# A change to a kernel

A Trainium2 kernel in Tile. Each change is traced through the code before it is run; then its result is given, and at the end why.

## The inputs

From the reference program:

~~~python
D_MODEL = 1024
BATCH = 1
SEQ = 1024
DEPTH = 1
DEC_BATCH = 8
DEC_SEQ = 16
PAST_LEN = 512
CHUNK = 64
Q_BLOCK = 128
H_G = 4
DK_G = 64
DV_G = 128
GATE_RANK = 16
GATE_TAU = 16.0
H_D = 4
DH_D = 64
DV_D = 2 * DH_D
D_FF = 2816
EPS = 1e-6
IN_SPLITS = (H_G * DK_G, H_G * DK_G, H_G * DV_G, GATE_RANK, H_G * DV_G,
             H_D * 2 * DH_D, H_D * 2 * DH_D, H_D * DV_D)
D_IN = H_G * DK_G * 2 + H_G * DV_G * 2 + GATE_RANK + H_D * 2 * DH_D * 2 + H_D * DV_D
MIX_WIDTH = H_G * DV_G + H_D * DV_D
kernel_name = "hybrid_gla_diffattn_streaming_step"
_drawn_inputs = setup_inputs
def setup_inputs(seed: int = 0) -> dict:
    key = jax.random.key(seed)
    ks = iter(jax.random.split(key, 40))
    nrm = lambda shape, scale: jax.random.normal(next(ks), shape, jnp.float32) * scale
    gain = lambda n: 1.0 + nrm((DEPTH, n), 0.05)
    return {
        "x_prompt": nrm((BATCH, SEQ, D_MODEL), 1.0),
        "x_sample": nrm((DEC_BATCH, DEC_SEQ, D_MODEL), 1.0),
        "state_gla": nrm((DEPTH, DEC_BATCH, H_G, DK_G, DV_G), 0.1),
        "cache_diff_k": nrm((DEPTH, DEC_BATCH, PAST_LEN, H_D, 2 * DH_D), 1.0),
        "cache_diff_v": nrm((DEPTH, DEC_BATCH, PAST_LEN, H_D, DV_D), 1.0),
        "w_in": nrm((DEPTH, D_MODEL, D_IN), D_MODEL ** -0.5),
        "w_gate_a2": nrm((DEPTH, GATE_RANK, H_G * DK_G), GATE_RANK ** -0.5),
        "b_gate_a": nrm((DEPTH, H_G * DK_G), 0.1),
        "gla_norm_g": gain(DV_G),
        "lambda_q1": nrm((DEPTH, DH_D), 0.1),
        "lambda_k1": nrm((DEPTH, DH_D), 0.1),
        "lambda_q2": nrm((DEPTH, DH_D), 0.1),
        "lambda_k2": nrm((DEPTH, DH_D), 0.1),
        "diff_norm_g": gain(DV_D),
        "w_out": nrm((DEPTH, MIX_WIDTH, D_MODEL), MIX_WIDTH ** -0.5),
        "mix_pre_g": gain(D_MODEL),
        "mix_post_g": gain(D_MODEL),
        "ffn1_pre_g": gain(D_MODEL),
        "ffn1_post_g": gain(D_MODEL),
        "ffn1_w_gate": nrm((DEPTH, D_MODEL, D_FF), D_MODEL ** -0.5),
        "ffn1_w_up": nrm((DEPTH, D_MODEL, D_FF), D_MODEL ** -0.5),
        "ffn1_w_down": nrm((DEPTH, D_FF, D_MODEL), D_FF ** -0.5),
        "ffn2_pre_g": gain(D_MODEL),
        "ffn2_post_g": gain(D_MODEL),
        "ffn2_w_gate": nrm((DEPTH, D_MODEL, D_FF), D_MODEL ** -0.5),
        "ffn2_w_up": nrm((DEPTH, D_MODEL, D_FF), D_MODEL ** -0.5),
        "ffn2_w_down": nrm((DEPTH, D_FF, D_MODEL), D_FF ** -0.5),
    }
def setup_inputs(seed=0):
    import zlib
    import numpy as np
    out = dict(_drawn_inputs(seed))
    spreads = {}
    factors = {}
    for name, (base, spread) in spreads.items():
        noise = np.random.default_rng([zlib.crc32(name.encode()), seed]).standard_normal(out[name].shape)
        drawn = base * np.exp(spread * noise) if base else spread * noise
        out[name] = __import__('jax').numpy.asarray(drawn.astype(out[name].dtype))
    for name, factor in factors.items():
        out[name] = (out[name] * factor).astype(out[name].dtype)
    return out
~~~

## The kernel

This version passes the check below. Parts that the changes do not touch are left out, as marked.

~~~python
from contextlib import ExitStack
import numpy as np
import concourse.bacc as _bacc
import concourse.bass as bass
import concourse.tile as tile
from concourse import bass_utils, mybir
from concourse.masks import make_identity
F32 = mybir.dt.float32
R = mybir.dt.float32r
U32 = mybir.dt.uint32
AF = mybir.ActivationFunctionType
ALU = mybir.AluOpType
AX = mybir.AxisListType
PSUM = bass.MemoryType.PSUM
D = 1024
FF = 2816
NJ = FF // 128
NT = 9
NTOK = NT * 128
SEQ = 1024
# ... lines 21 to 23 left out
EPS = 1e-6
NEG = -3e38
C_GQ, C_GK, C_GV, C_GR, C_GG, C_DQ, C_DK, C_DV = 0, 256, 512, 1024, 1040, 1552, 2064, 2576
def build(tc, nc, i, o, part="all"):
    st = ExitStack()
    pool = lambda name, bufs=1, es=st, **k: es.enter_context(
        tc.tile_pool(name=name, bufs=bufs, reuse_waits="tile", **k))
    dma = nc.sync.dma_start
    V, A, G, T = nc.vector, nc.scalar, nc.gpsimd, nc.tensor
    cst = pool("cst")
    sm = pool("sm", 4)
    gb = hp = xt = rawp = wp = pst = None
    sections = {}
    def open_mid():
        nonlocal gb, xt, rawp, wp
        e = sections["mid"] = ExitStack()
# ... lines 40 to 42 left out
        xt = pool("xt", 2, e)
    def open_right(mixer):
        nonlocal hp
        if "right" in sections:
            sections["right"].close()
        e = sections["right"] = ExitStack()
        if mixer:
            hp = e.enter_context(tc.tile_pool(name="hp", bufs=3, side="right", reuse_waits="tile"))
        else:
            return e.enter_context(tc.tile_pool(name="hf", bufs=1, side="right", reuse_waits="tile"))
    idt = cst.tile([128, 128], F32, name="idt")
    make_identity(nc, idt)
    nh = cst.tile([128, 4], F32, name="nh")
    G.memset(nh, -0.5)
    x1_d = tc.dram_tile((NTOK, D), F32, name="x1_d")
    x2_d = tc.dram_tile((NTOK, D), F32, name="x2_d")
    zt_d = tc.dram_tile((768, NTOK), F32, name="zt_d")
    pk_d = tc.dram_tile((NTOK, D), F32, name="pk_d")
    zv_d = tc.dram_tile((NTOK, 512), F32, name="zv_d")
    zg_d = tc.dram_tile((NTOK, 512), F32, name="zg_d")
    dq_d = tc.dram_tile((512, NTOK), F32, name="dq_d")
# ... lines 64 to 70 stand in the diff
    ys_o = o["y_sample"].rearrange("b s d -> (b s) d")
    rows = lambda ap, t: ap[t * 128:(t + 1) * 128, :]
    x_in = lambda t: rows(xp, t) if t < 8 else xs
    y_out = lambda t: rows(yp_o, t) if t < 8 else ys_o
    def gain(name):
        g = gb.tile([128, D], F32, name="gain")
        dma(out=g, in_=i[name].rearrange("l d -> (l d)").partition_broadcast(128))
        return g
    def rsq(ss, n, div=1.0, w=1):
        r = sm.tile([128, w], F32, name=f"r{w}")
# ... lines 81 to 92 stand in the diff
        A.copy(hi, src)
        V.tensor_tensor(out=lo, in0=src, in1=hi.bitcast(F32), op=ALU.subtract)
    def transposed(src, hi, lo, c0, nk, cols, banks=None):
        for q in range(0, nk, 4):
            pt = (banks or spare)()
            for k in range(4):
# ... lines 99 to 108 stand in the diff
    def postnorm(y, x, g, div, eng=None, junk=None):
        _, ss = sumsq(y, junk)
        r = rsq(ss, D, div)
        (eng or G).tensor_tensor(out=y, in0=y, in1=g, op=ALU.mult)
        V.scalar_tensor_tensor(out=y, in0=y, scalar=r, in1=x, op0=ALU.mult, op1=ALU.add)
    def load_x(src):
        x = xt.tile([128, D], F32, name="x")
        dma(out=x, in_=src)
        return x
    def new_h():
        return (hp.tile([128, 8, 384], R, name="hhi"), hp.tile([128, 8, 384], R, name="hlo"))
    def weight(src, p=None, eng=None):
        p = p or wp
        k, c = src.shape[1], src.shape[2]
        rw = rawp.tile([128, 1024], F32, name="rw")
        hi = p.tile([128, 1024], R, name="whi")
        lo = p.tile([128, 1024], R, name="wlo")
        v = lambda a: a[:, :k * c].rearrange("p (k c) -> p k c", k=k)
        dma(out=v(rw), in_=src)
        A.copy(hi[:, :k * c], rw[:, :k * c])
        (eng or V).tensor_tensor(out=lo[:, :k * c], in0=rw[:, :k * c], in1=hi.bitcast(F32)[:, :k * c], op=ALU.subtract)
        return v(hi), v(lo)
    def mm3(ps, a, b, first, last):
        T.matmul(ps, a[0], b[0], start=first, stop=False)
        T.matmul(ps, a[0], b[1], start=False, stop=False)
        T.matmul(ps, a[1], b[0], start=False, stop=last)
    def two(pair, *sl):
        return pair[0][sl], pair[1][sl]
    ALL = slice(None)
    tok = lambda t: slice(t * 128, t * 128 + 128)
    HT = 576
    def new_hc(p, names):
        return {a: (p.tile([128, 4, HT], R, name=a + "h"), p.tile([128, 4, HT], R, name=a + "l")) for a in names}
    def hc_part(pair, src, p, bank):
        w = 128 if p < 4 else 64
        pt = bank()
        for k in range(4):
# ... lines 146 to 159 stand in the diff
        wg, wu = kj(n + "_w_gate"), kj(n + "_w_up")
        wd = i[n + "_w_down"].rearrange("l (j p) d -> (l j) p d", p=128)
# ... lines 162 to 168 stand in the diff
            A.copy(hi, src)
            V.tensor_tensor(out=lo, in0=src, in1=hi.bitcast(F32), op=ALU.subtract)
        def wide(src):
            hi, lo = (fw.tile([128, 1024], R, name="w") for _ in range(2))
            split_w(src, hi, lo)
            return hi, lo
        def half(pair, c):
            return [x[:, c * 512:c * 512 + 512].rearrange("p (k c) -> p k c", k=4) for x in pair]
        rd = {}
        def load(j, cm):
            rg, ru = (fr.tile([128, 1024], F32, name="rw") for _ in range(2))
            for r, s in ((rg, wg), (ru, wu)):
                dma(out=r.rearrange("p (k c) -> p k c", k=8), in_=s[j])
            rd[j] = fr.tile([128, 1024], F32, name="rw")
            dma(out=rd[j], in_=wd[j])
            lo_, hi_ = slice(0, 512), slice(512, 1024)
            s12, s34 = (cm.tile([128, 1024], F32, name="cm") for _ in range(2))
            a1 = wide(rg)
            G.tensor_tensor(out=s12[:, lo_], in0=ru[:, lo_], in1=ru[:, hi_], op=ALU.add)
            G.tensor_tensor(out=s12[:, hi_], in0=s12[:, lo_], in1=rg[:, lo_], op=ALU.subtract)
            w12 = wide(s12)
            G.tensor_tensor(out=s34[:, lo_], in0=rg[:, lo_], in1=ru[:, lo_], op=ALU.subtract)
            G.tensor_tensor(out=s34[:, hi_], in0=rg[:, hi_], in1=s12[:, hi_], op=ALU.subtract)
            w34 = wide(s34)
            a22 = fw.tile([128, 1024], R, name="w")
            split_w(ru[:, hi_], a22[:, lo_], a22[:, hi_])
            W = {1: half(a1, 0), 2: half(a1, 1), 5: half(w12, 0), 6: half(w12, 1), 7: half(w34, 0), 3: half(w34, 1),
                 4: [a22[:, s].rearrange("p (k c) -> p k c", k=4) for s in (lo_, hi_)]}
            W["d"] = wide(rd[j])
            if j % 2:
                e, o_, m = rd.pop(j - 1), rd.pop(j), j // 2
                t12, t34 = (cm.tile([128, 1024], F32, name="cm") for _ in range(2))
                sub = lambda out, x, y: G.tensor_tensor(out=out, in0=x, in1=y, op=ALU.subtract)
                sub(t12[:, lo_], e[:, hi_], e[:, lo_])
                sub(t12[:, hi_], o_[:, hi_], t12[:, lo_])
                sub(t34[:, lo_], o_[:, hi_], e[:, hi_])
                sub(t34[:, hi_], o_[:, lo_], t12[:, hi_])
                for t_, pl in ((t12, slice(0, 2)), (t34, slice(2, 5, 2))):
# ... lines 207 to 212 stand in the diff
                cs = slice(s * 288, s * 288 + 288)
                for k in range(4):
                    for a, b in ((0, 0), (0, 1), (1, 0)):
                        T.matmul(ps[:, s, :288], A_[a][:, k], B_[b][:, k, cs], start=first and k == 0 and (a, b) == (0, 0),
                                 stop=k == 3 and a == 1, skip_group_check=not first)
        def gate_up(W, g, tm):
            bank = lambda: pb.tile([128, 2, 512], F32, name="b")
            buf = lambda nm: tm.tile([128, 2, 288], F32, name=nm)
            v = lambda ps: ps[:, :, :288]
            gv = lambda a: g[:, a].rearrange("p (s c) -> p s c", s=2)
            add = lambda x, ps: V.tensor_tensor(out=x, in0=x, in1=v(ps), op=ALU.add)
            X = bank()
            product(X, W[1], Hc["b11"], True)
            c11 = buf("c11")
            A.copy(c11, v(X))
            Y = bank()
            product(Y, W[2], Hc["b21"], True)
            add(c11, Y)
            A.activation(c11, c11, AF.Silu)
            product(X, W[6], Hc["t2"], False)
            c12 = buf("c12")
            A.copy(c12, v(X))
            Y = bank()
            product(Y, W[5], Hc["t1"], True)
            c22 = buf("c22")
            A.copy(c22, v(Y))
            product(X, W[7], Hc["t3"], False)
            add(c22, X)
            product(Y, W[3], Hc["b22"], False)
            add(c12, Y)
            A.activation(c12, c12, AF.Silu)
            product(X, W[4], Hc["t4"], False)
            V.tensor_tensor(out=gv(0), in0=c11, in1=v(X), op=ALU.mult)
            G.tensor_tensor(out=gv(1), in0=c12, in1=c22, op=ALU.mult)
        def sample_down(j, g, W, gs):
            hi, lo = (gs.tile([128, 2, 64], R, name=nm) for nm in ("gh", "gl"))
            split_t(hi, lo, g[:, :, 512:])
            if j == 0:
                acc.extend(pa.tile([128, 512], F32, name="pa") for _ in range(2))
            for h in range(2):
                cs = slice(h * 512, h * 512 + 512)
                for a, b in ((0, 0), (0, 1), (1, 0)):
                    T.matmul(acc[h], (hi, lo)[a].rearrange("p a c -> p (a c)"), W["d"][b][:, cs],
                             start=j == 0 and (a, b) == (0, 0), stop=j == NJ - 1 and a == 1)
        def g_sums(m, e, o_, cm):
            A1, B1, A2, B2 = e[:, 0, :512], e[:, 1, :512], o_[:, 0, :512], o_[:, 1, :512]
            s12, s34 = (cm.tile([128, 1024], F32, name="cm") for _ in range(2))
            lo_, hi_ = slice(0, 512), slice(512, 1024)
            G.tensor_tensor(out=s12[:, lo_], in0=B1, in1=B2, op=ALU.add)
            G.tensor_tensor(out=s12[:, hi_], in0=s12[:, lo_], in1=A1, op=ALU.subtract)
            G.tensor_tensor(out=s34[:, lo_], in0=A1, in1=B1, op=ALU.subtract)
            G.tensor_tensor(out=s34[:, hi_], in0=A2, in1=s12[:, hi_], op=ALU.subtract)
            for s_, pl in ((A1, place[1]), (A2, place[2]), (B2, place[4])):
# ... lines 266 to 286 stand in the diff
            gl_.append(g)
            sample_down(j, g, W, gs)
# ... lines 289 to 295 stand in the diff
        e1_close()
        if after:
            open_right(True)
        else:
            sections.pop("right").close()
# ... lines 301 to 307 stand in the diff
            A.copy(y[8][:, h * 512:h * 512 + 512], y8[h])
        gpost = gain(n + "_post_g")
        def operands(q, m, last):
            r = rawp.tile([128, 1024], F32, name="rw")
            if q > 3:
                dma(out=r, in_=gw_d[place[q], m])
            else:
                dma(out=r[:, :512], in_=gw_d[place[q], m, :, :512])
                dma(out=r[:, 512:], in_=wd[2 * m + (q > 1)][:, 512 * (q > 2):512 * (q > 2) + 512])
            hi, lo = (lw.tile([128, 1024], R, name="lw") if last else wp.tile([128, 1024], R, name=nm)
                      for nm in ("whi", "wlo"))
            split_w(r, hi, lo)
            return hi, lo
        def step(ps, q, m, ops, first, pairs=range(4)):
            hi, lo = ops
            for p in pairs:
                mms = [(x[:, tok(p)], z[:, 512:]) for x, z in ((hi, hi), (hi, lo), (lo, hi))]
                for c, (a, b) in enumerate(mms):
                    T.matmul(ps[p], a, b, start=first and m == 0 and c == 0, stop=m == NJ // 2 - 1 and c == 2,
                             skip_group_check=not first)
        def whole(ps, q, first):
            for m in range(NJ // 2):
                step(ps, q, m, operands(q, m, False), first)
        four = lambda nm: [p2.tile([128, 512], F32, name=nm) for _ in range(4)]
# ... lines 332 to 348 stand in the diff
            add(half_(p, 0), Y[p])
        whole(X, 6, False)
        for p in range(4):
            A.copy(half_(p, 1), X[p])
        Y = four("Y")
        whole(Y, 5, True)
        for p in range(4):
            A.copy(half_(p + 4, 1), Y[p])
        whole(X, 7, False)
        for p in range(4):
            add(half_(p + 4, 1), X[p])
        whole(Y, 3, False)
        for p in range(4):
            add(half_(p, 1), Y[p])
        if after:
            for m in range(NJ // 2):
# ... lines 365 to 381 stand in the diff
                ops.append(operands(4, m, True))
# ... lines 383 to 392 stand in the diff
        for m in range(n_main):
            while done < n_side and done * n_main < (m + 1) * n_side:
                next(side)
                done += 1
            next(main)
    w_in = i["w_in"].rearrange("l (k p) c -> p (l k) c", p=128)
    def load_trans(c0):
        return weight(w_in[:, :, c0:c0 + 128])
    def mm_trans(ps, W, h):
        for k in range(8):
            mm3(ps, two(W, ALL, k), two(h, ALL, k), k == 0, k == 7)
    def ev_qk(ps, s, n, b):
        if n < 2:
            A.copy(s, ps)
        else:
            A.mul(s, ps, 0.125)
        dma(out=zt_d[n * 128:n * 128 + 128, b * 384:b * 384 + 384], in_=s)
# ... lines 410 to 423 stand in the diff
        e0 = ExitStack()
        pst = pool("pst", 2, e0, space=PSUM)
        smp = pool("smp", 1, e0)
        kq = pool("kq", 1, e0)
        es = ExitStack()
        kv = pool("kv", 1, es)
        KS = [[(kv if p else kq).tile([128, 2, SEQ], R, name=f"ks{c}{p}") for c in range(2)] for p in range(2)]
        vS = [kv.tile([128, 512], F32, name=f"v{t}") for t in range(NT - 1)]
        ebl = smp.tile([128, 8, 2], F32, name="ebl")
        ebl8 = smp.tile([128, 2, NS], F32, name="ebl8")
        glag = smp.tile([128, 128], F32, name="glag")
        dma(out=glag, in_=bcast("gla_norm_g"))
        dng = smp.tile([128, 128], F32, name="dng")
        dma(out=dng, in_=bcast("diff_norm_g"))
# ... lines 438 to 440 left out
        for l, Hh in enumerate(lev):
            nb = 64 // Hh
            m = mk[:, l, :].rearrange("p (b r) -> p b r", r=Hh)
            G.affine_select(out=m, in_=m, compare_op=ALU.is_ge, fill=0.0, base=0,
                            pattern=[[-2 * Hh, nb], [0, Hh]], channel_multiplier=1)
            G.affine_select(out=m, in_=m, compare_op=ALU.is_ge, fill=0.0, base=Hh - 1,
                            pattern=[[2 * Hh, nb], [0, Hh]], channel_multiplier=-1)
        sel = kv.tile([128, 2], F32, name="sel")
        G.memset(sel, 0.0)
        XL = [kv.tile([128, 256], F32, name=f"XL{c}") for c in range(3)]
# ... lines 451 to 463 left out
        def nat(Wn, w, t, evac):
            W, step = Wn
            ps = psD.tile([128, 512], F32, name="pd")
# ... lines 467 to 469 left out
        def trans(W, b, evac):
            ps = psD.tile([128, 512], F32, name="pd")[:, :384]
            mm_trans(ps, W, H[b])
            evac(b, ps)
        def dense(units):
            ld = lambda u: load_trans(u[1]) if u[0] == "t" else load_nat(u[1], u[2])
            W = ld(units[0])
            for n, u in enumerate(units):
                Wn = ld(units[n + 1]) if n + 1 < len(units) else None
# ... lines 479 to 486 left out
                W = Wn
        def ev_gv(half):
            def f(t, ps):
                s = stg.tile([128, 384], F32, name="kt")
                A.copy(s[:, :256], ps)
                dma(out=rows(zv_d, t)[:, half * 256:half * 256 + 256], in_=s[:, :256])
# ... lines 493 to 495 left out
        def ev_dk(h):
            def f(b, ps):
                kt = stg.tile([128, 384], F32, name="kt")
                A.copy(kt, ps)
                n = 384 if b < 2 else 256
                cs = slice(b * 384, b * 384 + n)
                for c in range(2):
                    lo_p, hi_p = (slice(64, 128), slice(0, 64)) if c == 0 else (slice(0, 64), slice(64, 128))
                    K_ = KS[h // 2][c]
                    A.copy(K_[hi_p, h % 2, cs], kt[hi_p, :n])
                    V.tensor_tensor(out=K_[lo_p, h % 2, cs], in0=kt[hi_p, :n],
                                    in1=K_.bitcast(F32)[hi_p, h % 2, cs], op=ALU.subtract)
                if b == 2:
                    dma(out=sm_d[:, 0, tok(h)], in_=kt[:, 256:384])
                pt = pst.tile([128, 512], F32, name="pt")
                for q in range(3):
                    T.transpose(pt[:, tok(q)], kt[:, tok(q)], idt)
                kn = stg.tile([128, 3, 128], F32, name="kn")
                A.copy(kn, pt[:, :384].rearrange("p (q d) -> p q d", q=3))
                m = n // 128
                dma(out=nk_p[:, 3 * b:3 * b + m, h, :], in_=kn[:, :m, :])
                if b == 2:
                    dma(out=nk_s[:, h, :], in_=kn[:, 2, :])
            return f
        def ev_dq(h):
            def f(b, ps):
                qt = stg.tile([128, 384], F32, name="kt")
                A.mul(qt, ps, 0.125)
                n = 384 if b < 2 else 256
                dma(out=dq_d[h * 128:h * 128 + 128, b * 384:b * 384 + n], in_=qt[:, :n])
                if b == 2:
                    dma(out=sm_d[:, 1, tok(h)], in_=qt[:, 256:384])
# ... lines 528 to 530 left out
        def ev_dv(half):
            def f(t, ps):
                cs = slice(half * 256, half * 256 + 256)
                v = vS[t][:, cs] if t < 8 else stg.tile([128, 384], F32, name="kt")[:, :256]
                A.copy(v, ps)
                dma(out=(rows(nv_p, t) if t < 8 else nv_s)[:, cs], in_=v)
                if t == 8:
                    dma(out=sm_d[:, 2, cs], in_=v)
# ... lines 539 to 547 left out
            def f(t, ps):
                if off:
                    V.tensor_copy(grn[:, t, :], ps[:, :off])
                w = ps.shape[1] - off
                s = gt.tile([128, 272], F32, name="sg", bufs=2)
                A.activation(s[:, :w], ps[:, off:], AF.Silu)
                dma(out=rows(zg_d, t)[:, c0:c0 + w], in_=s[:, :w])
# ... lines 555 to 557 left out
        for _ in dense([("n", C_GR, 256, ev_gg(0, 16)), ("n", C_GR + 256, 272, ev_gg(240, 0))]):
            pass
        wa2 = gt.tile([16, 256], F32, name="wa2")
        dma(out=wa2, in_=i["w_gate_a2"].rearrange("l r c -> (l r) c"))
        ba = gt.tile([128, 2], F32, name="ba")
        dma(out=ba, in_=i["b_gate_a"].rearrange("l (a p) -> p (l a)", p=128))
# ... lines 564 to 568 left out
        for t in range(NT):
            pt = pst.tile([128, 512], F32, name="pt")
# ... lines 571 to 595 left out
        late = []
# ... lines 597 to 600 left out
        def gla_intra(t):
            L = TS if t == 8 else 128
            nb = 256 // L
# ... lines 604 to 606 left out
            kf, qf, bf, sp = z[:, :256], z[:, 256:512], z[:, 512:768], z[:, 768:]
# ... lines 608 to 622 left out
            for l, Hh in enumerate(lev):
# ... lines 624 to 629 left out
                X = XL[nl[0]]
# ... lines 631 to 663 left out
            def store():
                pt = pst.tile([128, 512], F32, name="pt")
# ... lines 666 to 671 left out
        lx = xt.tile([128, D], F32, name="xn")
        lam4 = lx[:, :256].rearrange("p (a d) -> p a d", a=4)
        for n, nm in enumerate(("lambda_q1", "lambda_k1", "lambda_q2", "lambda_k2")):
# ... lines 675 to 677 left out
        V.tensor_tensor(out=lt, in0=l4[:, :, 0, :], in1=l4[:, :, 1, :], op=ALU.mult)
        ls = sm.tile([128, 2, 2], F32, name="sums")[:, 0]
        V.tensor_reduce(ls, lt, axis=AX.X, op=ALU.add)
        A.activation(ls, ls, AF.Exp)
        neglam = smp.tile([128, 1], F32, name="neglam")
        V.scalar_tensor_tensor(out=neglam, in0=ls[:, 1:2], scalar=0.8 - 0.6, in1=ls[:, 0:1],
                               op0=ALU.subtract, op1=ALU.subtract)
        def attn(h, order):
# ... lines 686 to 691 left out
                qr = rawp.tile([128, 1024], F32, name="rw")[:, :256].rearrange("p (c t) -> p c t", c=2)
# ... lines 693 to 728 left out
            def flip(qi):
                w, rs = st1.pop(qi)
                wT = [ap_.tile([128, 4, 128], F32, name="wT", bufs=3) for _ in range(qi // 4 + 1)]
                for k0 in range(0, qi + 1, 4):
                    m = min(4, qi + 1 - k0)
                    pt = pst.tile([128, 512], F32, name="pt")
# ... lines 735 to 738 left out
            def values(qi):
                wT, rs = st2.pop(qi)
                pa = pst.tile([128, 512], F32, name="pt")
                for k in range(qi + 1):
                    T.matmul(pa[:, :128], wT[k // 4][:, k % 4, :], vS[k][:, tok(h)], start=k == 0, stop=k == qi)
                on = ap_.tile([128, 128], F32, name="on", bufs=2)
                V.tensor_scalar(on, pa[:, :128], rs[:, 0:1], None, op0=ALU.mult)
                ss = sm.tile([128, 1], F32, name="ss")
# ... lines 747 to 767 left out
        V.scalar_tensor_tensor(out=cf, in0=par[1], scalar=neglam, in1=par[0], op0=ALU.mult, op1=ALU.add)
        V.tensor_tensor(out=C[0], in0=C[0], in1=C[1], op=ALU.add)
# ... lines 770 to 779 left out
        def operands():
# ... lines 781 to 788 left out
            junk = f1[:, 1024:]
# ... lines 790 to 826 left out
        def gla_inter(t, mix):
# ... lines 828 to 894 left out
            ss = sm.tile([128, 4], F32, name="ss4")
# ... lines 896 to 903 left out
        def stream(s):
# ... lines 905 to 918 left out
            for h in range(4):
                pt = pst.tile([128, 512], F32, name="pt")
# ... lines 921 to 927 left out
            S = psY.tile([128, 512], F32, name="py")
# ... lines 929 to 941 left out
            A.activation(e[:, 512 + s * TS:512 + s * TS + TS], S2[:, :TS], AF.Exp, bias=mx[:, 0:1],
                         accum_out=sums[:, 1:2])
# ... lines 944 to 959 left out
        def sample_norm():
            oc = mp.tile([128, 4, 128], F32, name="oc", bufs=1)
            sq = junk
            ss = sm.tile([128, 4], F32, name="ss4")
# ... lines 964 to 970 left out
        def sample_flip(oc, mT):
            pt = pst.tile([128, 512], F32, name="pt")
            for a in range(4):
                T.transpose(pt[:, tok(a)], oc[:, a, :], idt)
            pv = pt.rearrange("p (a h r) -> p a h r", a=4, h=4)
            hi, lo, hf = (m[:, 4:8, :].rearrange("p h (a r) -> p a h r", a=4)
                          for m in (mT[0], mT[1], mT[0].bitcast(F32)))
            A.copy(hi, pv)
            V.tensor_tensor(out=lo, in0=pv, in1=hf, op=ALU.subtract)
        Wo += [weight(wo[:, k:k + 1, :], wp if k < 4 else wop) for k in range(2, 8)]
        gpost = gain("mix_post_g")
        gpre = gain(finish_gain)
# ... lines 983 to 985 left out
        def advance():
            if point[0] % 2 == 0 and streams:
                active.append(streams.pop(0))
# ... lines 989 to 992 left out
        def w_out(t, mT, last=False):
            y = mp.tile([128, D], F32, name="y")
            py = [psY.tile([128, 512], F32, name="py") for _ in range(2)] if last else []
            for a, b in [(k, hf) for k in range(8) for hf in range(2)] if last else \
                    [(k, hf) for hf in range(2) for k in range(8)]:
                if a == 0 and not last:
                    py.append(psY.tile([128, 512], F32, name="py"))
                cs = slice(b * 512, b * 512 + 512)
                mm3(py[b], two(mT, ALL, a), two(Wo[a], ALL, 0, cs), a == 0, a == 7)
                if a == 7:
                    A.copy(y[:, cs], py[b])
# ... lines 1004 to 1022 stand in the diff
        for n, t in enumerate(perm):
            mix = mp.tile([128, D], F32, name="mix", bufs=1)
            mT = mp.tile([128, 8, 128], R, name="mhi"), mp.tile([128, 8, 128], R, name="mlo")
            if t != 8:
                dma(out=mix[:, 512:], in_=rows(mix_d, t))
            gla_inter(t, mix)
            advance()
            if n == 8:
                transposed(mix, mT[0], mT[1], 0, 8, ALL, lambda: psU.tile([128, 512], F32, name="pu"))
            if prev:
                w_out(*prev)
            if oc is None and not active and not streams:
                oc = sample_norm()
            if n < 8:
                transposed(mix, mT[0], mT[1], 0, 4 if t == 8 else 8, ALL)
            if t == 8:
                sample_flip(oc, mT)
# ... lines 1040 to 1124 stand in the diff
          "gla_norm_g", "lambda_q1", "lambda_k1", "lambda_q2", "lambda_k2", "diff_norm_g", "w_out", "mix_pre_g",
          "mix_post_g", "ffn1_pre_g", "ffn1_post_g", "ffn1_w_gate", "ffn1_w_up", "ffn1_w_down", "ffn2_pre_g",
          "ffn2_post_g", "ffn2_w_gate", "ffn2_w_up", "ffn2_w_down")
OUTPUTS = {"y_prompt": (1, SEQ, D), "y_sample": (NS, TS, D), "state_p": (1, 1, 4, 64, 128),
           "new_k_p": (1, 1, SEQ, 4, 128), "new_v_p": (1, 1, SEQ, 4, 128), "state_s": (1, NS, 4, 64, 128),
           "new_k_s": (1, NS, TS, 4, 128), "new_v_s": (1, NS, TS, 4, 128)}
def kernel(**inputs):
    arrays = {n: np.ascontiguousarray(inputs[n]) for n in INPUTS}
    nc = _bacc.Bacc("TRN2", target_bir_lowering=False, num_devices=1, dynamic_dma_scratch_size=1024)
# ... lines 1134 to 1141 left out
~~~

## The check

Each version is built for the chip and then run in the instruction-level simulator with its race detector on. The run must end, and the outputs must be finite and agree with the reference within bounds. A version can fail by a data race, a semaphore race, a deadlock, NaN or inf, wrong values, a read of memory that it has not written, or a refusal by the build. The simulator fills memory that was never written with NaN and refuses most reads of bytes that still belong to an earlier tile. Tile gives a tile its slot at its first write; tiles of one tag take their slots in the order in which the code first writes them, while other ready work may be reordered; a deadlock over slots is found when the kernel is built.

## Change 1, to the kernel above

~~~diff
--- before.py
+++ after.py
@@ -64,7 +64,6 @@
     sm_d = tc.dram_tile((128, 3, 512), F32, name="sm_d")
     mix_d = tc.dram_tile((SEQ, 512), F32, name="mix_d")
     xn_d = tc.dram_tile((NTOK, D), F32, name="xn_d")
-    ts_d = tc.dram_tile((2 * 2 * 128, D), F32, name="ts_d")
     xp = i["x_prompt"].rearrange("b s d -> (b s) d")
     xs = i["x_sample"].rearrange("b s d -> (b s) d")
     yp_o = o["y_prompt"].rearrange("b s d -> (b s) d")
@@ -81,12 +80,10 @@
         V.tensor_scalar(r, ss, div * div / n, EPS * div * div, op0=ALU.mult, op1=ALU.add)
         G.tensor_tensor(out=r, in0=r, in1=nh[:, :w], op=ALU.pow)
         return r
-    def sumsq(x, xn=None, w=128):
+    def sumsq(x, xn=None):
         xn = xt.tile([128, D], F32, name="xn") if xn is None else xn
         ss = sm.tile([128, 1], F32, name="ss")
-        if w < 128:
-            V.memset(ss, 1.0)
-        A.activation(xn[:w], x, AF.Square, accum_out=ss[:w])
+        A.activation(xn, x, AF.Square, accum_out=ss)
         return xn, ss
     spare = lambda: pst.tile([128, 512], F32, name="pt")
     def split_t(hi, lo, src):
@@ -99,10 +96,10 @@
                 T.transpose(pt[:, k * 128:(k + 1) * 128], src[:, (q + k) * 128:(q + k + 1) * 128], idt)
             sl = (slice(None), slice(c0 + q, c0 + q + 4), cols)
             split_t(hi[sl], lo[sl], pt.rearrange("p (k t) -> p k t", k=4))
-    def scaled(x, g, out=None, xn=None, w=128):
-        xn, ss = sumsq(x[:w], xn, w)
+    def scaled(x, g, out=None, xn=None):
+        xn, ss = sumsq(x, xn)
         out = xn if out is None else out
-        V.scalar_tensor_tensor(out=out[:w], in0=x[:w], scalar=rsq(ss, D)[:w], in1=g[:w], op0=ALU.mult, op1=ALU.mult)
+        V.scalar_tensor_tensor(out=out, in0=x, scalar=rsq(ss, D), in1=g, op0=ALU.mult, op1=ALU.mult)
         return out
     def to_h(xn, h, tt, banks=None):
         transposed(xn, h[0], h[1], 0, 8, slice(tt * 128, tt * 128 + 128), banks)
@@ -146,14 +143,26 @@
             T.transpose(pt[:, k * w:k * w + w], src[:w, k * 128:k * 128 + 128], idt[:w, :w])
         sl = (slice(None), slice(None), slice(p * 128, p * 128 + w))
         split_t(pair[0][sl], pair[1][sl], pt[:, :4 * w].rearrange("p (k t) -> p k t", k=4))
+    def hc_tile(Hc, x, t, bank):
+        for c in range(2):
+            if t < 8:
+                hc_part(Hc[("b11", "b21", "x4", "b22")[2 * (t // 4) + c]], x[:, c * 512:c * 512 + 512], t % 4, bank)
+                continue
+            pt = bank()
+            for k in range(4):
+                T.transpose(pt[:, tok(k)], x[:, c * 512 + k * 128:c * 512 + k * 128 + 128], idt)
+            pv = pt.rearrange("p (k a t) -> p k a t", k=4, a=2)
+            for a, nm in enumerate((("b11", "x4"), ("b21", "b22"))[c]):
+                hi, lo = (z[:, :, 512:] for z in Hc[nm])
+                split_t(hi, lo, pv[:, :, a])
     def pair_sums(xa, xb, w=128):
         a1, a2, b1, b2 = (x[:w, c:c + 512] for x in (xa, xb) for c in (0, 512))
-        sub = lambda o_, x, y: G.tensor_tensor(out=o_, in0=x, in1=y, op=ALU.subtract)
-        sub(a1, b1, a1)
-        sub(b1, b2, b1)
-        sub(b2, b2, a1)
-        sub(a2, a2, b2)
-    def ffn(n, Hc, start, x_src, finish, after=None, tail=None):
+        sub = lambda e, o_, x, y: e.tensor_tensor(out=o_, in0=x, in1=y, op=ALU.subtract)
+        sub(V, a1, b1, a1)
+        sub(G, b1, b2, b1)
+        sub(V, b2, b2, a1)
+        sub(G, a2, a2, b2)
+    def ffn(n, hf, Hc, start, x_src, finish, after=None, tail=None):
         gw_d = tc.dram_tile((7, NJ // 2, 128, 1024), F32, name=n + "_gw")
         place = {5: 0, 6: 1, 7: 2, 3: 3, 4: 4, 1: 5, 2: 6}
         kj = lambda nm: i[nm].rearrange("l (k p) (j c) -> (l j) p k c", p=128, c=128)
@@ -162,7 +171,7 @@
         e1 = ExitStack()
         fr = pool("fr", 4, e1)
         fw = pool("fw", 12, e1)
-        Hc = {**Hc, **new_hc(pool("hb", 1, e1), ("t1", "t3", "t4"))}
+        Hc = {**Hc, **new_hc(pool("hb", 1, e1), ("t1", "t2", "t3"))}
         pb = pool("pb", 3, e1, space=PSUM)
         pa = pool("pa", 2, e1, space=PSUM)
         def split_w(src, hi, lo):
@@ -207,6 +216,22 @@
                     dma(out=gw_d[pl, m, :, 512:].rearrange("i p c -> p i c"),
                         in_=t_.rearrange("p (i c) -> p i c", i=2))
             return W
+        def load_plain(j):
+            rg, ru = (fr.tile([128, 1024], F32, name="rw") for _ in range(2))
+            for r, s in ((rg, wg), (ru, wu)):
+                dma(out=r.rearrange("p (k c) -> p k c", k=8), in_=s[j])
+            rd[j] = fr.tile([128, 1024], F32, name="rw")
+            dma(out=rd[j], in_=wd[j])
+            return [[half(w, 0), half(w, 1)] for w in (wide(rg), wide(ru))]
+        def plain(W, g, tm, a):
+            v = lambda ps: ps[:, :, :288]
+            gu = [pb.tile([128, 2, 512], F32, name="b") for _ in range(2)]
+            for ps, w in zip(gu, W):
+                product(ps, w[0], Hc[("b11", "x4")[a]], True)
+                product(ps, w[1], Hc[("b21", "b22")[a]], False)
+            s = tm.tile([128, 2, 288], F32, name="c11")
+            A.activation(s, v(gu[0]), AF.Silu)
+            V.tensor_tensor(out=g[:, a].rearrange("p (s c) -> p s c", s=2), in0=s, in1=v(gu[1]), op=ALU.mult)
         acc = []
         def product(ps, A_, B_, first):
             for s in range(2):
@@ -266,21 +291,42 @@
                 dma(out=gw_d[pl, m, :, :512], in_=s_)
             for s_, pl in ((s12, slice(0, 2)), (s34, slice(2, 4))):
                 dma(out=gw_d[pl, m, :, :512].rearrange("i p c -> p i c"), in_=s_.rearrange("p (i c) -> p i c", i=2))
-        nb = [0]
-        def start_bank():
-            nb[0] += 1
-            return pa.tile([128, 512], F32, name="pa")
-        es = ExitStack()
-        start(Hc, es, start_bank)
-        es.close()
         es = ExitStack()
         cm = pool("cm", 3, es)
         gp = pool("gp", 2, es)
         tm = pool("tm", 1, es)
         gs = pool("gs", 2, es)
-        W = load(0, cm)
-        gl_, late = [], None
-        for j in range(NJ):
+        row = lambda: fw.tile([128, 1024], F32, name="w")
+        bank1 = lambda: pa.tile([128, 512], F32, name="pa")
+        def bank2():
+            return pb.tile([128, 2, 512], F32, name="b")[:, 0]
+        if start:
+            start(Hc, (0, 1, 2, 8, 3), row, lambda: cm.tile([128, 1024], F32, name="cm"), bank2)
+        W = load_plain(0)
+        rd0 = rd[0]
+        g = gp.tile([128, 2, HT], F32, name="g")
+        plain(W, g, tm, 0)
+        if start:
+            start(Hc, (4, 5, 6, 7), row, None, bank1)
+        Wn = load(1, cm)
+        rest = []
+        for p in (0, 1, 4, 2, 3):
+            w = 128 if p < 4 else 64
+            xa, xb = row(), row()
+            dma(out=xa[:w], in_=rows(xn_d, p) if p < 4 else xn_d[SEQ:SEQ + 64, :])
+            dma(out=xb[:w], in_=rows(xn_d, p + 4) if p < 4 else xn_d[SEQ + 64:, :])
+            pair_sums(xa, xb, w)
+            for nm, x, c in (("t2", xb, 512), ("t1", xa, 0), ("t3", xb, 0)):
+                hc_part(Hc[nm], x[:, c:c + 512], p, bank1)
+            rest.append((xa, p))
+        plain(W, g, tm, 1)
+        Hc["t4"] = new_hc(hf, ("x4",))["x4"]
+        for x, p in rest:
+            hc_part(Hc["t4"], x[:, 512:], p, bank1)
+        sample_down(0, g, {"d": wide(rd0)}, gs)
+        gl_ = [g]
+        for j in range(1, NJ):
+            W = Wn
             Wn = load(j + 1, cm) if j + 1 < NJ else None
             g = gp.tile([128, 2, HT], F32, name="g")
             gate_up(W, g, tm)
@@ -289,7 +335,6 @@
             if j % 2:
                 g_sums(j // 2, *gl_, cm)
                 gl_ = []
-            W = Wn
         es.close()
         y8 = acc
         e1_close = e1.close
@@ -301,7 +346,9 @@
         open_mid()
         e2 = ExitStack()
         yp = pool("yp", 1, e2)
-        lw = pool("lw", 10 if after else 22, e2)
+        lw = pool("lw", 8 if after else 22, e2)
+        hs = pool("hs", 2, e2)
+        junk = yp.tile([128, D], F32, name="junk")
         p2 = pool("p2", 4, e2, space=PSUM)
         y = [yp.tile([128, D], F32, name=f"y{t}") for t in range(NT)]
         for h in range(2):
@@ -332,17 +379,36 @@
         bank = lambda: p2.tile([128, 512], F32, name="Y")
         half_ = lambda t, h: y[t][:, h * 512:h * 512 + 512]
         add = lambda o_, ps: V.tensor_tensor(out=o_, in0=o_, in1=ps, op=ALU.add)
-        def done(t, eng=G):
+        def done(t):
             x = load_x(x_src(t))
-            postnorm(y[t], x, gpost, 2.0, eng)
-            finish(t, y[t])
+            postnorm(y[t], x, gpost, 2.0, G, junk)
+            return finish(t, y[t], junk)
+        xl, s2 = {}, {}
+        def ahead(t):
+            xl[t] = load_x(x_src(t))
+            ss = yp.tile([128, 1], F32, name=f"ss{t}")
+            A.activation(junk[:, 512:], half_(t, 1), AF.Square, accum_out=ss)
+            s2[t] = ss
+            V.tensor_scalar(ss, ss, 4.0 / D, EPS * 4.0, op0=ALU.mult, op1=ALU.add)
+            G.tensor_tensor(out=half_(t, 1), in0=half_(t, 1), in1=gpost[:, 512:], op=ALU.mult)
+        def done_last(t):
+            ps = X[t - 4]
+            ss = sm.tile([128, 1], F32, name="ss")
+            A.activation(junk[:, :512], ps, AF.Square, accum_out=ss)
+            V.tensor_tensor(out=half_(t, 0), in0=ps, in1=gpost[:, :512], op=ALU.mult)
+            r = sm.tile([128, 1], F32, name="r1")
+            V.tensor_scalar(r, ss, 4.0 / D, s2[t], op0=ALU.mult, op1=ALU.add)
+            G.tensor_tensor(out=r, in0=r, in1=nh[:, :1], op=ALU.pow)
+            for h in (1, 0):
+                V.scalar_tensor_tensor(out=half_(t, h), in0=half_(t, h), scalar=r,
+                                       in1=xl[t][:, h * 512:h * 512 + 512], op0=ALU.mult, op1=ALU.add)
         X = four("X")
         whole(X, 1, True)
         for p in range(4):
             A.copy(half_(p, 0), X[p])
-        done(8)
+        xn = done(8)
         if after:
-            after(8, y[8], bank)
+            after(8, xn, bank)
         Y = four("Y")
         whole(Y, 2, True)
         for p in range(4):
@@ -365,17 +431,15 @@
                 step(X, 4, m, operands(4, m, True), False)
                 if m in (1, 4, 7, 9):
                     t = (1, 4, 7, 9).index(m)
-                    done(t)
-                    after(t, y[t], bank)
-            for p in range(4):
-                A.copy(half_(p + 4, 0), X[p])
+                    after(t, done(t), bank)
+            for t in (4, 5):
+                ahead(t)
             def one(t):
-                def f():
-                    with tc.high_priority(offset=150):
-                        done(t)
-                        after(t, y[t], bank)
-                return f
-            tail(bank, lambda: xt.tile([128, D], F32, name="xn")[:, :384], [one(t) for t in range(4, 8)])
+                done_last(t)
+                after(t, finish(t, y[t], junk), bank)
+                if t < 6:
+                    ahead(t + 2)
+            tail(bank, lambda: hs.tile([128, 384], F32, name="hs"), one)
         else:
             ops = []
             for m in range(NJ // 2):
@@ -383,10 +447,13 @@
                 if m in (1, 4, 7, 9):
                     done((1, 4, 7, 9).index(m))
             for p in range(4):
+                ahead(p + 4)
                 for m in range(NJ // 2):
                     step(X, 4, m, ops[m], False, (p,))
-                A.copy(half_(p + 4, 0), X[p])
-                done(p + 4, V if p == 3 else G)
+                done_last(p + 4)
+                for h in (1, 0):
+                    cs = slice(h * 512, h * 512 + 512)
+                    dma(out=y_out(p + 4)[:, cs], in_=y[p + 4][:, cs])
         e2.close()
     def weave(main, n_main, side, n_side):
         done = 0
@@ -410,14 +477,14 @@
     gqk = []
     def w_in_ahead():
         for c in (C_GK, C_GK + 128, C_GQ, C_GQ + 128):
-            gqk.append(load_trans(c))
+            gqk.append(weight(w_in[:, :, c:c + 128], eng=G))
     def w_in_head(b, ps_tile, st_tile, after):
         for n in range(4):
             ps = ps_tile()[:, :384]
             mm_trans(ps, gqk[n], H2[b])
+            if after:
+                after.pop(0)()
             ev_qk(ps, st_tile(), n, b)
-            for f in after[n]:
-                f()
     def mixer(H, finish_gain):
         bcast = lambda nm: i[nm].rearrange("l d -> (l d)").partition_broadcast(128)
         nonlocal pst
@@ -1004,19 +1071,11 @@
                     advance()
             postnorm(y, load_x(rows(x1_d, t)), gpost, 1.0, V if last else G, junk)
             dma(out=rows(x2_d, t), in_=y)
-            dma(out=rows(xn_d, t), in_=scaled(y, gpre))
+            xn = scaled(y, gpre)
+            dma(out=rows(xn_d, t), in_=xn)
+            return xn
         Hc = {}
-        def early_a(t):
-            x = load_x(rows(xn_d, t))
-            hc_part(Hc["b11"], x[:, :512], t, spare)
-            hc_part(Hc["b21"], x[:, 512:], t, spare)
-        def early_pair(p):
-            xa, xb = load_x(rows(xn_d, p)), load_x(rows(xn_d, p + 4))
-            hc_part(Hc["b22"], xb[:, 512:], p, spare)
-            pair_sums(xa, xb)
-            hc_part(Hc["t2"], xb[:, 512:], p, spare)
-            for q, x in enumerate((xa, xb)):
-                dma(out=rows(ts_d, 2 * p + q), in_=x)
+        early = lambda t: hc_tile(Hc, load_x(rows(xn_d, t)), t, spare)
         advance()
         prev = oc = None
         done = 0
@@ -1040,85 +1099,58 @@
             advance()
             if n == 7:
                 assert not streams and not active
-                Hc.update(new_hc(open_right(False), ("b11", "b21", "b22", "t2")))
-                early_a(0)
-                early_a(1)
-                early_pair(0)
+                hf = open_right(False)
+                Hc.update(new_hc(hf, ALL_B))
+                for a in (0, 1, 2):
+                    early(a)
             if n == 8:
-                early_a(2)
-                early_a(3)
-                early_pair(1)
+                for a in (3, 8, 4):
+                    early(a)
             prev = (t, mT)
-        w_out(*prev, last=True)
+            if n == 8:
+                early(5)
+        xn = w_out(*prev, last=True)
+        early(6)
+        hc_tile(Hc, xn, 7, spare)
         e3.close()
         e0.close()
-        return Hc
+        return hf, Hc
     perm = (0, 1, 2, 3, 4, 5, 8, 6, 7)
-    ALL_B = ("b11", "b21", "b22", "t2")
-    def start1(Hc, es, bank):
-        sp = pool("sp", 5, es)
-        so = pool("so", 1, es)
-        g = so.tile([128, D], F32, name="g")
-        junk = so.tile([128, D], F32, name="junk")
-        dma(out=g, in_=i["ffn1_pre_g"].rearrange("l d -> (l d)").partition_broadcast(128))
-        for p in range(5):
-            w = 128 if p < 4 else 64
-            xa, xb = (sp.tile([128, D], F32, name="x") for _ in range(2))
-            dma(out=xa[:w], in_=x_in(p) if p < 4 else xs[:64])
-            dma(out=xb[:w], in_=x_in(p + 4) if p < 4 else xs[64:])
-            for x in (xa, xb):
-                scaled(x, g, x, junk, w)
-            hc_part(Hc["b11"], xa[:, :512], p, bank)
-            hc_part(Hc["b21"], xa[:, 512:], p, bank)
-            hc_part(Hc["b22"], xb[:, 512:], p, bank)
-            pair_sums(xa, xb, w)
-            for nm, x, c in (("t2", xb, 512), ("t1", xa, 0), ("t3", xb, 0), ("t4", xa, 512)):
-                hc_part(Hc[nm], x[:, c:c + 512], p, bank)
-    def start2(Hc, es, bank):
-        sp = pool("sp", 7, es)
-        new = lambda: sp.tile([128, D], F32, name="x")
-        rest = []
-        for p in (4, 2, 3):
-            w = 128 if p < 4 else 64
-            xa, xb = new(), new()
-            dma(out=xa[:w], in_=rows(xn_d, p) if p < 4 else xn_d[SEQ:SEQ + 64, :])
-            dma(out=xb[:w], in_=rows(xn_d, p + 4) if p < 4 else xn_d[SEQ + 64:, :])
-            if p == 4:
-                hc_part(Hc["b11"], xa[:, :512], p, bank)
-                hc_part(Hc["b21"], xa[:, 512:], p, bank)
-            hc_part(Hc["b22"], xb[:, 512:], p, bank)
-            pair_sums(xa, xb, w)
-            hc_part(Hc["t2"], xb[:, 512:], p, bank)
-            rest.append((p, xa, xb))
-        for p in range(2):
-            xa, xb = new(), new()
-            for q, x in enumerate((xa, xb)):
-                dma(out=x, in_=rows(ts_d, 2 * p + q))
-            rest.append((p, xa, xb))
-        for p, xa, xb in rest:
-            for nm, x, c in (("t1", xa, 0), ("t3", xb, 0), ("t4", xa, 512)):
-                hc_part(Hc[nm], x[:, c:c + 512], p, bank)
+    ALL_B = ("b11", "b21", "x4", "b22")
+    pre = []
+    def start1(Hc, tiles, row, more, bank):
+        if more:
+            pre.extend(more() for _ in range(2))
+        for t in tiles:
+            x = row()
+            dma(out=x, in_=x_in(t))
+            if t == 0:
+                dma(out=pre[0], in_=i["ffn1_pre_g"].rearrange("l d -> (l d)").partition_broadcast(128))
+            scaled(x, pre[0], x, pre[1])
+            dma(out=rows(xn_d, t), in_=x)
+            hc_tile(Hc, x, t, bank)
     gm = None
     H2 = {}
-    def fin1(t, y):
+    def fin1(t, y, junk):
         nonlocal gm
         if gm is None:
             gm = gain("mix_pre_g")
         dma(out=rows(x1_d, t), in_=y)
-        scaled(y, gm, y)
-    def after1(t, y, banks):
+        xn = xt.tile([128, D], F32, name="xn")
+        return scaled(y, gm, xn, junk)
+    def after1(t, xn, banks):
         if t // 3 not in H2:
             H2[t // 3] = new_h()
-        to_h(y, H2[t // 3], t % 3, banks)
-    def tail1(bank, st, ones):
+        to_h(xn, H2[t // 3], t % 3, banks)
+    def tail1(bank, st, one):
         w_in_ahead()
-        ones[0]()
-        w_in_head(0, bank, st, [[ones[1]], [ones[2]], [], [ones[3]]])
-        w_in_head(1, bank, st, [[]] * 4)
-    ffn("ffn1", new_hc(open_right(False), ALL_B), start1, x_in, fin1, after1, tail1)
-    Hc = mixer(H2, "ffn2_pre_g")
+        w_in_head(0, bank, st, [lambda t=t: one(t) for t in range(4, 8)])
+        w_in_head(1, bank, st, [])
+    hf = open_right(False)
+    ffn("ffn1", hf, new_hc(hf, ALL_B), start1, x_in, fin1, after1, tail1)
+    hf, Hc = mixer(H2, "ffn2_pre_g")
     sections["mid"].close()
-    ffn("ffn2", Hc, start2, lambda t: rows(x2_d, t), lambda t, y: dma(out=y_out(t), in_=y))
+    ffn("ffn2", hf, Hc, None, lambda t: rows(x2_d, t), lambda t, y, junk: dma(out=y_out(t), in_=y))
     sections["mid"].close()
     st.close()
 INPUTS = ("x_prompt", "x_sample", "state_gla", "cache_diff_k", "cache_diff_v", "w_in", "w_gate_a2", "b_gate_a",
~~~

### Trace

1. Hunks in order.
- `ts_d` goes; `sumsq` and `scaled` lose `w`.
- New `hc_tile`: tile t<8 fills b11/b21 (t<4) or x4/b22; t=8 splits 64/64 tokens into columns 512:576.
- `pair_sums`: two subtractions move to V.
- `ffn` gains `hf`; pool `hb` holds t1, t2, t3; t4 reuses tag x4.
- New `load_plain`, `plain`: fr, fw, pb, tm.
- Start section rewritten: `row()` tiles share fw's tag "w" (12 slots); loop runs from j=1.
- lw 10→8, new `hs`, `junk`; new `ahead`, `done_last`; ffn2's tail adds two DMAs.
- `w_in_ahead` uses G; `w_in_head` runs callbacks before `ev_qk`.
- Mixer `early`, `start1`, `fin1` rewritten.

2. Is the algebra kept? With xa=(a1,a2), xb=(b1,b2): a1←b1−a1, b1←b2−b1, b2←b2−(b1−a1), a2←a2−b2. Same order and operands, and Tile orders V against G. Both SBUF inputs start at partition 0, so the quadrant hang cannot arise. In `hc_tile`, t=8, `pv[:, :, a]` takes tokens 0:64 for a=0 (b11, b21) and 64:128 for a=1 (x4, b22), matching `xn_d[SEQ:SEQ + 64]` and `xn_d[SEQ + 64:]`. `plain(…, 0)` forms W_lo·b11+W_hi·b21, and a=1 forms W_lo·x4+W_hi·b22: the direct products.

3. Who writes before `plain` reads? ffn1: tiles (0,1,2,8,3) cover b11/b21 columns 0:576 before `plain(W, g, tm, 0)`; tiles 4–7 plus 8 cover x4/b22 before `plain(W, g, tm, 1)`. `dma(out=rows(xn_d, t), in_=x)` writes all nine row blocks before the pair loop reads them. ffn2: `early` covers 0,1,2,3,8,4,5,6 and `hc_tile(Hc, xn, 7, spare)` the last. With perm (0,1,2,3,4,5,8,6,7), `w_out(*prev)` at n=7 has finished tile 8 and at n=8 tile 6, so every `early(t)` follows its `xn_d` write.

4. Do the twelve "w" slots suffice? First writes in ffn1, in code order: rows 0,1,2,8,3 (five, released after their transposes); `wide(rg)`, `wide(ru)`: 4 tiles, held until `plain(W, g, tm, 1)`. Rows 4–7 are transient. `load(1, cm)`: a1 2, w12 2, w34 2, a22 1, `W["d"]` 2, which is 9 tiles. The tag is the variable-independent `name="w"` in all three: `wide`, `a22` and `row = lambda: fw.tile([128, 1024], F32, name="w")`. The sum is 4+9=13 against `fw = pool("fw", 12, e1)`.

5. Does 13 block by itself? The 13th tile needs a release of W's four, which needs `plain(W, g, tm, 1)` to run. That call reads W, x4, b22 and two pb tiles. It is written after the pair loop, but other ready work may be reordered. Its pb tiles come after plain 0's in tag order and before `gate_up`'s; its `c11` and `g` are free once plain 0 ends; the pair loop uses pa. Its inputs come from rows 4–7, written before `load(1)`'s tiles. So plain 1 can be hoisted, the four slots are released, and 9 remain held.

6. When do the nine go? Their readers are in `gate_up` for j=1: W[1] needs b11, W[2] b21, W[6] t2, W[5] t1, W[7] t3, W[3] b22, W[4] t4, and `W["d"]` in `sample_down(1)`. `product` reads columns 0:288 and 288:576 of each Hc tensor, so it needs all five pairs. `product(X, W[1], Hc["b11"], True)` and `product(Y, W[2], Hc["b21"], True)` need no pair data and can run early: a1's two tiles are released, leaving 7. w12 holds W[5] and W[6], which need t1, t2; w34 holds W[7], needing t3; a22 needs t4; "d" needs g complete. These 7 stay until the pair loop ends, leaving 5 slots.

7. The pair loop against 5 free slots. Each trip first-writes xa, xb. xb's last reader is `hc_part(Hc["t3"], …)`, in the trip. xa is kept by `rest.append((xa, p))` until `hc_part(Hc["t4"], x[:, 512:], p, bank1)`.
- p=0: xa, xb; afterwards 1 held.
- p=1: peak 3, then 2.
- p=4: peak 4, then 3.
- p=2: peak 5, then 4.
- p=3: xa takes the fifth slot; xb needs a sixth. Total 7+5+1=13 > 12.

8. Can an xa be released early? t4's new tile takes the x4 slot (hf has bufs=1) once plain 1 has read the old x4, which step 5 allows. But `hc_part` for t4 first needs `pt = bank()`, a "pa" tile, and tiles of one tag are first written in code order. The t4 banks are written after all fifteen banks of the pair loop, including p=3's three. Those transposes read xb and xa of p=3 after `pair_sums`, which needs xb of p=3. The cycle: xb(p=3) waits for a "w" slot; xa(0,1,4,2) wait for t4's pa tiles, which wait behind p=3's pa tiles; w12, w34, a22 and "d" wait for t1–t4 complete; xa(3) waits for xb(3). No holder can release. `wide(rd0)` comes later in tag order and does not help. The count is the same in ffn2, where `start` is None. This is a slot deadlock even under the most favourable reordering.

9. Is the early release of a1 itself sound? If it did not happen, 9 would be held and the loop would stop at p=4 (2 held, xa takes the third slot, xb has none). The count fails either way.

10. Other pools in this section. fr (4): `load_plain` holds rd0; `load(1)` takes rg, ru, rd[1] once the first rg, ru are split, giving 4, which fits. cm (3): pre[0], pre[1] live until tile 7 is scaled, which depends on nothing from `load(1)`; s12, s34, t12, t34 then rotate, each released by `wide`, a subtraction or a DMA.

11. The tail. `done_last` reads X[t−4] after the last `step`; r = 4/D·ss + (4/D·ss₂ + 4·EPS), equal to `rsq` with div=2 over both halves. Half 1 is scaled by gpost in `ahead`, half 0 written from PSUM with one PSUM input. In ffn1, tag "x" has 2 slots: ahead(4), ahead(5), then ahead(6) after `done_last(4)` has read xl[4]. In ffn2 tiles 4–7 leave through the two new DMAs. `ev_qk` holds a "Y" bank while `after` takes two more of four, which fits. SBUF totals cannot be formed, since lines 40–42 are left out; hf still holds four pairs and hb three, the `sp`/`so` pools go, and lw drops 8 KiB while junk and hs add 7 KiB.

12. Weighing. Values and first writes close in steps 2, 3 and 11. The fault found is the cycle over "w" and "pa" slots in steps 7–8, certain on every schedule given the tag ordering, and met at build time before any simulation. A space refusal is possible but not shown by the printed lines. The forecast is a deadlock found when the kernel is built.

Verdict before the run: it deadlocks (chance of passing: 17 in 100).

### Result

The version deadlocked.

~~~text
DeadlockException: Deadlock detected!
Tile rw_1030 (needed by I-1032, InstDMACopy from kernel.py::190) is waiting for a slot of tag 'rw' (without tag= or offset=, a tile's tag is its name) of pool 'fr' (bufs=4); all of that tag's slots are held by rw_251, rw_793, rw_794, rw_797.
Tile w_611 (needed by I-613, InstDMACopy from kernel.py::317) is waiting for a slot of tag 'w' (without tag= or offset=, a tile's tag is its name) of pool 'fw' (bufs=12); all of that tag's slots are held by w_469, w_470, w_475, w_476, w_479, w_482, w_483, w_494, w_523, w_552, w_581, w_610.
If the tiles on a line above must be live at the same time, raise bufs= for their tag or give some of them another tag.
  line 1168, in kernel: with tile.TileContext(nc, schedule_with_timeline_sim=True) as tc:
~~~

## Trying a fix

Steps 7 and 8 found it: `w_611` is the p=3 `xb`; the holders of `fw` are load(1)'s last seven, `w_469` to `w_483`, and five `xa`, `w_494` to `w_610`. The `rw_1030` line follows from it. `rest` must go, so each trip frees its `xa`.

~~~diff
--- before.py
+++ after.py
@@ -310,5 +310,6 @@
             start(Hc, (4, 5, 6, 7), row, None, bank1)
         Wn = load(1, cm)
-        rest = []
+        plain(W, g, tm, 1)
+        Hc["t4"] = new_hc(hf, ("x4",))["x4"]
         for p in (0, 1, 4, 2, 3):
             w = 128 if p < 4 else 64
@@ -317,11 +318,6 @@
             dma(out=xb[:w], in_=rows(xn_d, p + 4) if p < 4 else xn_d[SEQ + 64:, :])
             pair_sums(xa, xb, w)
-            for nm, x, c in (("t2", xb, 512), ("t1", xa, 0), ("t3", xb, 0)):
+            for nm, x, c in (("t2", xb, 512), ("t1", xa, 0), ("t3", xb, 0), ("t4", xa, 512)):
                 hc_part(Hc[nm], x[:, c:c + 512], p, bank1)
-            rest.append((xa, p))
-        plain(W, g, tm, 1)
-        Hc["t4"] = new_hc(hf, ("x4",))["x4"]
-        for x, p in rest:
-            hc_part(Hc["t4"], x[:, 512:], p, bank1)
         sample_down(0, g, {"d": wide(rd0)}, gs)
         gl_ = [g]
~~~

`plain(W, g, tm, 1)` needs no slot behind load(1), so it frees W's four and the old x4. A trip then holds at most 9+2=11 of twelve "w" slots, all returned at its end, and `wide(rd0)` again makes 11. Values and pool sizes stay the same. The risk left is a fault that the deadlock hid: a slot cycle in the second phase, or in the mixer, where lines are left out. Chance of passing: 77 in 100.

The patched version passed the check.

The run confirms that both slot waits are gone and that the second phase and the partly left-out mixer hid no further fault; it was a run of the check, not on a chip. The patch cures the fault for the check. In return, the pair loop's first write of t4 waits until `plain(W, g, tm, 1)` has read the old x4. "`rest` must go" is too strong: a larger `bufs` for "w", or a tag of their own for the `xa` tiles, would also break the wait if SBUF has the room.

## Why change 1 failed

The rule is the check's own: a tile gets its slot at its first write, and tiles of one tag are first written in code order. A tile kept across trips therefore holds its slot until its last reader runs, and here that reader needed a "pa" bank written after the loop.

Before the change, `start1` built t4 within each trip. `start2` did keep tiles in a list, but in its own pool `sp` with 7 slots, with t4's storage in `hb`, and it closed before `load(0, cm)`.

On a chip. The build stops while the instructions are being ordered, so no program exists and nothing reaches a chip.

The trace in hindsight. Steps 7 and 8 decided it, and no run contradicts them. The list of holders settles step 9's doubt: a1's tiles were released early, since the stop came at p=3, not p=4. Step 5's argument also bears weight in the patched version, where `load(1, cm)` still stands before `plain(W, g, tm, 1)`: the build found no deadlock there. Step 10 counted "rw" only through `load(1, cm)`; the reported "rw" wait belongs to a later load. Its holder `rw_251` is likely `rd0`, kept until `wide(rd0)`, whose "w" tiles come behind `w_611`, so this wait went with the "w" cycle. Step 11 left the space sum open on left-out lines; the patched version's pass shows that the pools fit. Step 8's claim that ffn2 would stop in the same way was not tested alone.

To carry over. When a change moves staging tiles onto a tag that also holds other live tiles, such as prefetched weights, count the tiles alive at the last trip of the loop against bufs. Include tiles kept in a list whose last reader needs a tile of another tag that the code writes after the loop.
